# A change to a kernel

A Trainium2 kernel in raw Bass. Each change is traced through the code before it is run; then its result is given, and at the end why.

## The inputs

From the reference program:

~~~python
D_MODEL = 1024
BATCH = 1
SEQ = 512
DEPTH = 1
N_ATTN_HEADS = 8
ATTN_HEAD_DIM = 64
ATTN_WIDTH = N_ATTN_HEADS * ATTN_HEAD_DIM
MOBA_BLOCK = 256
MOBA_TOPK = 3
MOBA_QCHUNK = 64
ROPE_THETA = 10000.0
N_MLSTM_HEADS = 4
MLSTM_HEAD_DIM = 128
MLSTM_WIDTH = N_MLSTM_HEADS * MLSTM_HEAD_DIM
MLSTM_CHUNK = 64
MLSTM_CONV = 4
D_FF = 2816
FFN_CONV = 3
D_IN = 3 * ATTN_WIDTH + 4 * MLSTM_WIDTH + 2 * N_MLSTM_HEADS + 2 * D_MODEL
EPS = 1e-6
NEG = -1e30
kernel_name = "hybrid_moba_mlstm_convglu_block"
_drawn_inputs = setup_inputs
def setup_inputs(seed: int = 0) -> dict:
    key = jax.random.key(seed)
    ks = jax.random.split(key, 16)
    def nrm(k, shape, scale):
        return jax.random.normal(k, shape, jnp.float32) * scale
    x = nrm(ks[0], (BATCH, SEQ, D_MODEL), 1.0)
    positions = jnp.broadcast_to(jnp.arange(SEQ, dtype=jnp.int32), (BATCH, SEQ))
    return {
        "x": x,
        "positions": positions,
        "norm_mix_g": 1.0 + nrm(ks[1], (DEPTH, D_MODEL), 0.02),
        "w_in": nrm(ks[2], (DEPTH, D_MODEL, D_IN), D_MODEL ** -0.5),
        "conv_mlstm": nrm(ks[3], (DEPTH, MLSTM_CONV, 2 * MLSTM_WIDTH), MLSTM_CONV ** -0.5),
        "i_bias": nrm(ks[4], (DEPTH, N_MLSTM_HEADS), 0.1),
        "f_bias": 3.0 + nrm(ks[5], (DEPTH, N_MLSTM_HEADS), 0.5),
        "mlstm_norm_g": 1.0 + nrm(ks[6], (DEPTH, MLSTM_WIDTH), 0.02),
        "w_branch_attn": nrm(ks[7], (DEPTH, ATTN_WIDTH, D_MODEL), ATTN_WIDTH ** -0.5),
        "w_branch_mlstm": nrm(ks[8], (DEPTH, MLSTM_WIDTH, D_MODEL), MLSTM_WIDTH ** -0.5),
        "w_out": nrm(ks[9], (DEPTH, D_MODEL, D_MODEL), D_MODEL ** -0.5),
        "norm_ffn_g": 1.0 + nrm(ks[10], (DEPTH, D_MODEL), 0.02),
        "w_up": nrm(ks[11], (DEPTH, D_MODEL, 2 * D_FF), D_MODEL ** -0.5),
        "conv_ffn": nrm(ks[12], (DEPTH, FFN_CONV, 2 * D_FF), FFN_CONV ** -0.5),
        "w_down": nrm(ks[13], (DEPTH, D_FF, D_MODEL), D_FF ** -0.5),
        "norm_final_g": 1.0 + nrm(ks[14], (D_MODEL,), 0.02),
    }
def setup_inputs(seed=0):
    import zlib
    import numpy as np
    out = dict(_drawn_inputs(seed))
    spreads = {}
    factors = {'norm_mix_g': 4.526,
     'i_bias': 8.0,
     'mlstm_norm_g': 8.0,
     'norm_ffn_g': 4.043,
     'norm_final_g': 2.876}
    for name, (base, spread) in spreads.items():
        noise = np.random.default_rng([zlib.crc32(name.encode()), seed]).standard_normal(out[name].shape)
        drawn = base * np.exp(spread * noise) if base else spread * noise
        out[name] = __import__('jax').numpy.asarray(drawn.astype(out[name].dtype))
    for name, factor in factors.items():
        out[name] = (out[name] * factor).astype(out[name].dtype)
    return out
~~~

## The kernel

This version passes the check below. Parts that the changes do not touch are left out, as marked.

~~~python
from contextlib import ExitStack
import numpy as np
import concourse.bass as bass
from concourse import mybir
P = 128
F32 = mybir.dt.float32
F32R = mybir.dt.float32r
BF16 = mybir.dt.bfloat16
I32 = mybir.dt.int32
ALU = mybir.AluOpType
ACT = mybir.ActivationFunctionType
AX_X = mybir.AxisListType.X
SEQ, D = 512, 1024
NT = SEQ // P
KT = D // P
AH, AD = 8, 64
MH, MD = 4, 128
BW = 512
FF = 2816
NF = FF // P
GROUP = (12, 10)
EPS = 1e-6
NEG = -1e30
COL_IF = 7 * BW
# ... lines 25 to 27 left out
TWO_PI = 6.283185307179586
# ... lines 29 to 35 left out
MLS = 27
def split_12bit(value, parts):
    out = []
    for _ in range(parts):
# ... lines 40 to 44 left out
class BankPlan:
    def __init__(self):
        self.at, self.uses, self.fulls = {}, [0] * 8, [0] * 8
    def use(self, tag, bank, signals_full=True):
        self.fulls[bank] += signals_full
        self.at[tag] = (bank, self.uses[bank], self.fulls[bank])
        self.uses[bank] += 1
def plan_banks():
    plan = BankPlan()
# ... lines 54 to 56 left out
    for c in range(NBLK):
# ... lines 58 to 67 left out
        if 0 <= c - ATT - 1 < 16:
            for e in range(2):
                plan.use(("probT", c - ATT - 1, e), 4 + e)
        if 0 <= c - ATT - 2 < 16 and (c - ATT - 2) % 4 == 0:
            plan.use(("attn", (c - ATT - 2) // 4), 6, signals_full=False)
        if 0 <= c - ATT - 6 <= 12 and (c - ATT - 6) % 4 == 0:
            plan.use(("attnT", (c - ATT - 6) // 4), 7)
        if 0 <= c - MLS < 8:
            if (c - MLS) % 2 == 0:
                plan.use(("decay", (c - MLS) // 2), 6)
            for e in range(2):
# ... lines 79 to 86 stand in the diff
        plan.use(tag, ring % 4)
        ring += 1
    for n in range(4):
        ring_use(("y", n, 0))
# ... lines 91 to 111 left out
def build(nc, x, positions, norm_mix_g, w_in, conv_mlstm, i_bias, f_bias, mlstm_norm_g, w_branch_attn,
          w_branch_mlstm, w_out, norm_ffn_g, w_up, conv_ffn, w_down, norm_final_g, inv_freq, out):
    plan = plan_banks().at
    x_v = x.rearrange("b (t p) d -> p (b t) d", p=P)
    out_v = out.rearrange("b (t p) d -> p (b t) d", p=P)
    w_in2 = w_in[0].rearrange("(k p) c -> p k c", p=P)
# ... lines 118 to 123 left out
    with ctx:
        base = [-(-nc.sbuf_base // 64) * 64]
        ctx.enter_context(nc.sbuf_tensor("arena", [P, (nc.sbuf_usable_end - base[0] - 64) // 4], F32))
# ... lines 127 to 131 left out
        def place(name, shape, dt, at):
            return nc.alloc_sbuf_tensor_at(name, shape, dt, offset=at)
# ... lines 134 to 139 left out
        out_sb = place("out_sb", [P, NT, D], F32, at_h)
        gF = place("gF", [P, D], F32, at_h + 16384)
# ... lines 142 to 144 left out
        o_sig = place("o_sig", [P, NT, BW], F32, at_x)
# ... lines 146 to 148 left out
        cv = place("cv", [P, 2, 2, SEQ], F32, at_x)
        sil = place("sil", [P, 2, SEQ], F32, at_x + 8192)
# ... lines 151 to 153 left out
        hmT_hi = place("hmT_hi", [P, 4, SEQ], F32R, at_a)
        hmT_lo = place("hmT_lo", [P, 4, SEQ], F32R, at_a + 8192)
        x2 = place("x2", [P, NT, D], F32, at_a)
# ... lines 157 to 177 left out
        wif_hi = place("wif_hi", [P, KT, P], F32R, at_e)
        wif_lo = place("wif_lo", [P, KT, P], F32R, at_e + 4096)
# ... lines 180 to 184 left out
        act_lo = place("act_lo", [P, GROUP[0], SEQ], F32R, at_b + GROUP[0] * SEQ * 4)
        assert at_b + 2 * GROUP[0] * SEQ * 4 <= at_e + 8256
        def small(name, shape, dt):
            n = 4 if dt != BF16 else 2
# ... lines 189 to 213 stand in the diff
        seed_i = small("seed_i", [P, 4], I32)
        rstd = small("rstd", [P, 4], F32)
        newt = small("newt", [P, 4], F32)
        nmax = small("nmax", [P, 2, 2], F32)
        rsum = small("rsum", [P, 2, AH], F32)
        rinv = small("rinv", [P, AH], F32)
# ... lines 220 to 226 stand in the diff
            return par_a[:, 16 + 8 * j + c:17 + 8 * j + c]
        def tap_f(j, c):
            if j == 2:
                return par_a[:, bass.ds(52 + c, 1)]
            return par_b[:, bass.ds(2 * NF * j + c, 1)]
        ps = ctx.enter_context(nc.psum_tensor("ps", [P, 8, 512], F32))
        def sem(name):
            return ctx.enter_context(nc.semaphore(name))
        bank_full = [sem(f"bank_full{b}") for b in range(8)]
        bank_free = [sem(f"bank_free{b}") for b in range(8)]
        raw_loaded = [sem(f"raw_loaded{i}") for i in range(2)]
        hi_ready, lo_ready = sem("hi_ready"), sem("lo_ready")
        x_loaded = [sem(f"x_loaded{t}") for t in range(NT)]
        x_again = sem("x_again")
        params_loaded, conv_loaded = sem("params_loaded"), sem("conv_loaded")
        pos_loaded, bias_loaded, wif_loaded = sem("pos_loaded"), sem("bias_loaded"), sem("wif_loaded")
        gf_loaded, out_stored = sem("gf_loaded"), sem("out_stored")
        consts = sem("consts")
        wif_zeroed, wif_hi_ready, wif_ready = sem("wif_zeroed"), sem("wif_hi_ready"), sem("wif_ready")
        stage_T, params_ready = sem("stage_T"), sem("params_ready")
        sumsq_ready, diag_ready, h_hi_ready, hT_ready = sem("sumsq_ready"), sem("diag_ready"), sem("h_hi_ready"), sem("hT_ready")
        angles_ready, trig_ready = sem("angles_ready"), sem("trig_ready")
        rope_done = sem("rope_done")
        f_row, f_abs, f_ln, rows_ready, expm_ready = sem("f_row"), sem("f_abs"), sem("f_ln"), sem("rows_ready"), sem("expm_ready")
        max_ready, pv_done, tok_ready, at_hi_ready, atT_ready = (
            sem("max_ready"), sem("pv_done"), sem("tok_ready"), sem("at_hi_ready"), sem("atT_ready"))
        conv_tap, conv_tanh, conv_done = sem("conv_tap"), sem("conv_tanh"), sem("conv_done")
        ones_col = sem("ones_col")
        o_tanh, o_ready = sem("o_tanh"), sem("o_ready")
        em_ready, decay_ready, hm_raw, hm_sq, hm_ready = (
            sem("em_ready"), sem("decay_ready"), sem("hm_raw"), sem("hm_sq"), sem("hm_ready"))
        hm_hi_ready, hmT_ready = sem("hm_hi_ready"), sem("hmT_ready")
        m32_ready, mrg_hi_ready, mrg_ready = sem("m32_ready"), sem("mrg_hi_ready"), sem("mrg_ready")
        glu_tap, glu_silu, glu_prod, glu_hi, act_ready = (
# ... lines 261 to 266 stand in the diff
            eng.wait_ge(bank_full[bank], full)
        def wait_freed(eng, tag):
            bank, k, _ = plan[tag]
            eng.wait_ge(bank_free[bank], k + 1)
        def wait_bank(eng, tag):
            bank, k, _ = plan[tag]
            if k:
                eng.wait_ge(bank_free[bank], k)
        def B(tag):
            return ps[:, plan[tag][0], :]
# ... lines 277 to 280 left out
        class Steps:
            def __init__(self, eng, s):
                self.eng, self.s, self.n = eng, s, 0
            def mark(self, ins):
                ins.then_inc(self.s, 1)
                self.n = self.n + 1
                return self.n
            def link(self, ins):
                self.eng.wait_ge(self.s, self.mark(ins))
# ... lines 290 to 294 left out
        def wait_slot(eng, n):
# ... lines 296 to 304 left out
            for g in range(2):
# ... lines 306 to 312 left out
                if m == last:
                    wait_full(eng, ("down", g, 3, 1))
# ... lines 315 to 317 left out
        def _(sp):
            def load(n, parts, wait=True):
                if n >= 2 and wait:
                    sp.wait_ge(lo_ready, n - 1)
                for k, (src, shape) in enumerate(parts):
                    dst = raw[:, n % 2, k * 1024:(k + 1) * 1024].rearrange("p (k c) -> p k c", k=shape)
                    sp.dma_start(dst, src).then_inc(raw_loaded[n % 2], 16)
# ... lines 325 to 330 left out
            sp.dma_start(x_sb[:, 0, :], x_v[:, 0, :]).then_inc(x_loaded[0], 16)
            load(0, rect(w_in2, 0, 0, BW))
            sp.dma_start(stg_a[16:48, :], conv_mlstm[0].rearrange("j (c p) -> (j c) p", p=P)).then_inc(params_loaded, 16)
            sp.dma_start(stg_a[48:52, :], mlstm_norm_g[0].rearrange("(k p) -> k p", p=P)).then_inc(params_loaded, 16)
            sp.dma_start(stg_a[52:96, :], conv_ffn[0, 2].rearrange("(c p) -> c p", p=P)).then_inc(params_loaded, 16)
            for t in range(1, NT):
                sp.dma_start(x_sb[:, t, :], x_v[:, t, :]).then_inc(x_loaded[t], 16)
# ... lines 338 to 350 left out
            unit(U_O1, w_out2, BW)
            for g in range(2):
                with sp.Fori(0, GROUP[g] // 2) as it:
                    for j in range(2):
                        n = N_UP[g] + j
                        sp.wait_ge(lo_ready, 2 * it + (n - 1))
                        col = (2 * it + (g * GROUP[0] + j)) * P
                        for s in range(2):
                            dst = raw[:, n % 2, s * 1024:(s + 1) * 1024].rearrange("p (k c) -> p k c", k=KT)
                            sp.dma_start(dst, w_up2[:, :, bass.ds(col + s * FF, P)]).then_inc(raw_loaded[n % 2], 16)
# ... lines 361 to 370 stand in the diff
            pool.dma_start(pos_i[:, :], positions.rearrange("o (t p) -> p (o t)", p=P),
                           allow_slow_non_contiguous=True).then_inc(pos_loaded, 16)
            pool.dma_start(invf[:, :], inv_freq[0].partition_broadcast(P)).then_inc(pos_loaded, 16)
            steps.link(pool.memset(ident[:, :], 0.0))
# ... lines 375 to 394 stand in the diff
            steps.link(pool.tensor_tensor(ang.rearrange("p (t c) -> p t c", t=NT),
                                   pos_f[:, :].unsqueeze(2).to_broadcast([P, NT, 32]),
                                   invf[:, :].unsqueeze(1).to_broadcast([P, NT, 32]), ALU.mult))
            steps.link(pool.tensor_scalar(t0, ang, 4097.0, None, ALU.mult))
            steps.link(pool.tensor_tensor(t1, t0, ang, ALU.subtract))
            steps.link(pool.tensor_tensor(a_hi, t0, t1, ALU.subtract))
            steps.link(pool.tensor_tensor(a_lo, ang, a_hi, ALU.subtract))
            c1, c2, c3, c4 = split_12bit(1.0 / TWO_PI, 4)
            steps.link(pool.tensor_scalar(acc, a_hi, c4, None, ALU.mult))
            for part, c in ((a_lo, c3), (a_hi, c3), (a_lo, c2)):
                steps.link(pool.tensor_scalar(t0, part, c, None, ALU.mult))
                steps.link(pool.tensor_tensor(acc, acc, t0, ALU.add))
            for part, c in ((a_lo, c1), (a_hi, c2), (a_hi, c1)):
                steps.link(pool.tensor_scalar(t0, part, c, None, ALU.mult))
                steps.link(pool.tensor_scalar(t1, t0, ROUND, -ROUND, ALU.add, ALU.add))
                steps.link(pool.tensor_tensor(t0, t0, t1, ALU.subtract))
                steps.link(pool.tensor_tensor(acc, acc, t0, ALU.add))
            for dst, shift in ((trig[:, 1, :], 0.25), (acc, 0.0)):
                steps.link(pool.tensor_scalar(t0, acc, shift, None, ALU.add))
                steps.link(pool.tensor_scalar(t1, t0, ROUND, -ROUND, ALU.add, ALU.add))
                steps.link(pool.tensor_tensor(t0, t0, t1, ALU.subtract))
                ins = pool.tensor_scalar(dst, t0, -0.4999999, 0.4999999, ALU.max, ALU.min)
                if shift:
# ... lines 418 to 423 stand in the diff
            pool.dma_start(x2[:, :, :], x_v).then_inc(x_again, 16)
            wait_full(pool, ("up", NF - 1, 1))
            pool.dma_start(gF[:, :], norm_final_g.partition_broadcast(P)).then_inc(gf_loaded, 16)
        @block.scalar
        def _(act):
            steps = Steps(act, act_step)
            act.dma_start(stg_a[0:8, :], norm_mix_g[0].rearrange("(k p) -> k p", p=P)).then_inc(params_loaded, 16)
            act.dma_start(stg_a[8:16, :], norm_ffn_g[0].rearrange("(k p) -> k p", p=P)).then_inc(params_loaded, 16)
            def split_hi(n):
                act.wait_ge(raw_loaded[n % 2], 32 * (n // 2 + 1))
                wait_slot(act, n)
                act.activation(w_hi[:, n % 4, :], raw[:, n % 2, :], ACT.Copy).then_inc(hi_ready, 1)
            def norm_square(stage, t):
# ... lines 437 to 445 left out
                act.activation(sq[:, :], src[:, t, :], ACT.Square,
                               accum_out=ss[:, t:t + 1]).then_inc(sumsq_ready, 1)
            def norm_hi(stage, t):
                for j in range(2):
                    wait_freed(act, (f"norm{stage}", t, j))
                    act.activation(hT_hi[:, 4 * j:4 * j + 4, t * P:(t + 1) * P], h32[:, t % 2, j, :, :],
                                   ACT.Copy).then_inc(h_hi_ready, 1)
# ... lines 453 to 461 left out
            def attn_exp(g):
                i, hp = g // 4, g % 4
                n = (i + 1) * P
                act.wait_ge(max_ready, g + 1)
                for e in range(2):
# ... lines 467 to 471 left out
                    act.activation(prob[:, e, 0:n], B(("score", g, e))[:, 0:n], ACT.Exp, bias=nmax[:, g % 2, e:e + 1],
                                   accum_out=rsum[:, i % 2, h:h + 1]).then_inc(freesem(("score", g, e)), 1)
# ... lines 474 to 479 left out
            def mlstm_exp(g):
                i, hp = g // 2, g % 2
# ... lines 482 to 498 left out
            for c in range(NBLK):
# ... lines 500 to 502 left out
                if c == 0:
                    act.wait_ge(angles_ready, 1)
                    act.activation(cosT[:, :, :], trig[:, 1, :].rearrange("p (t c) -> p t c", t=NT), ACT.Sin, scale=TWO_PI)
                    act.activation(sinT[:, :, 0, :], trig[:, 0, :].rearrange("p (t c) -> p t c", t=NT), ACT.Sin,
                                   scale=-TWO_PI)
                    act.activation(sinT[:, :, 1, :], trig[:, 0, :].rearrange("p (t c) -> p t c", t=NT), ACT.Sin,
                                   scale=TWO_PI).then_inc(trig_ready, 1)
                if c == 1:
                    norm_hi(1, 3)
                if c == 2:
                    act.wait_ge(wif_loaded, 16)
                    act.wait_ge(wif_zeroed, 1)
                    act.activation(wif_hi[:, :, 0:4], wif_raw[:, :, 0:4], ACT.Copy)
                    act.activation(wif_hi[:, :, 32:36], wif_raw[:, :, 4:8], ACT.Copy).then_inc(wif_hi_ready, 1)
                if 12 <= c < 20:
# ... lines 518 to 521 left out
                    act.activation(cacc[:, m % 2, :], B(tag), ACT.Copy, scale=tap_m(3, m)).then_inc(conv_tap, 1)
# ... lines 523 to 525 left out
                elif 20 <= c < 24:
# ... lines 527 to 529 left out
                    act.activation(vm[:, c - 20, :, 0:MD], B(tag).rearrange("p (h d) -> p h d", h=MH),
                                   ACT.Copy).then_inc(freesem(tag), 1)
                elif 24 <= c < 28:
                    wait_full(act, tag)
                    act.activation(o_sig[:, c - 24, :], B(tag), ACT.Tanh, scale=0.5).then_inc(freesem(tag), 1)
# ... lines 535 to 537 left out
                elif c >= 28:
                    wait_full(act, tag)
                    dst = (gate_a0, gate_m, gate_a1)[(c - 28) // 4]
                    act.activation(dst[:, c % 4, :], B(tag), ACT.Tanh, scale=0.5).then_inc(freesem(tag), 1)
                if 2 <= c <= 9:
# ... lines 543 to 546 left out
                    act.activation(dst, B(rt).rearrange("p (h t) -> p h t", h=4), ACT.Copy,
                                   scale=0.125 if r < NT else 1.0).then_inc(freesem(rt), 1)
                if c == 8:
                    act.wait_ge(bias_loaded, 32)
                    wait_full(act, ("gates_if",))
                    act.activation(rows[:, 0, :], ps[32:36, 4, :], ACT.Identity, bias=bias_if[32:36, :]).then_inc(f_row, 1)
                    act.activation(rows[:, 3, :], ps[0:4, 4, :], ACT.Identity, bias=bias_if[0:4, :]).then_inc(bank_free[4], 1)
# ... lines 554 to 563 left out
                if 0 <= c - ATT - 6 <= 12 and (c - ATT - 6) % 4 == 0:
                    i = (c - ATT - 6) // 4
                    wait_full(act, ("attnT", i))
                    act.activation(atT_hi[:, :, i * P:(i + 1) * P],
                                   B(("attnT", i)).rearrange("p (k t) -> p k t", k=4), ACT.Copy).then_inc(at_hi_ready, 1)
                if 12 <= c < 20:
                    m = c - 12
                    wait_freed(act, tag)
# ... lines 572 to 581 stand in the diff
                    act.wait_ge(hm_raw, g + 1)
                    if g >= 1:
# ... lines 584 to 590 stand in the diff
                act.wait_ge(m32_ready, n + 1)
                dst = (mrg_hi0, mrg_hi1)[n // 4]
                act.activation(dst[:, n % 4, :], prob[:, n % 2, :], ACT.Copy, scale=0.5).then_inc(mrg_hi_ready, 1)
            for n in range(4):
# ... lines 595 to 599 left out
            for m in range(4):
# ... lines 601 to 603 left out
                act.activation(gate_m[:, m, :], B(("gate", m)), ACT.Tanh, scale=0.5).then_inc(freesem(("gate", m)), 1)
# ... lines 605 to 620 left out
            def glu(g, f, n, bank_at, it):
                f0 = g * GROUP[0]
                for s in range(2):
                    bank, _, full = plan[("up", f, s)]
# ... lines 625 to 627 left out
                    act.activation(cv[:, f % 2, s, :], ps[:, bank, :], ACT.Copy,
                                   scale=tap_f(2, 4 * it + (f + NF * s))).then_inc(glu_tap, 1)
                m = n + 4
                act.wait_ge(raw_loaded[m % 2], 32 * (m // 2 + 1) + 64 * it)
                act.activation(w_hi[:, m % 4, :], raw[:, m % 2, :], ACT.Copy).then_inc(hi_ready, 1)
                bank, k, _ = plan[("up", f, 0)]
# ... lines 634 to 636 left out
                act.activation(sil[:, f % 2, :], cv[:, f % 2, 0, :], ACT.Silu).then_inc(glu_silu, 1)
                act.wait_ge(glu_prod, 4 * it + (f + 1))
                act.activation(act_hi[:, bass.ds(4 * it + (f - f0), 1), :], sil[:, f % 2:f % 2 + 1, :],
                               ACT.Copy).then_inc(glu_hi, 1)
# ... lines 641 to 652 left out
                    glu(g, f0 + j, n0 + j, None, 0)
                for d in range(GROUP[g] // 2):
                    if N_DOWN[g] + d + 4 < N_LOADS:
                        split_hi(N_DOWN[g] + d + 4)
# ... lines 657 to 664 stand in the diff
            link, mark = steps.link, steps.mark
            def split_lo(n):
                dve.wait_ge(hi_ready, n + 1)
                dve.tensor_tensor(w_lo[:, n % 4, :], raw[:, n % 2, :], w_hi[:, n % 4, :].bitcast(F32),
                                  ALU.subtract).then_inc(lo_ready, 1)
            def rsqrt(sums, count, cols):
                v, y, t = var[:, 0:cols], rstd[:, 0:cols], newt[:, 0:cols]
                link(dve.tensor_scalar(v, sums, 1.0 / count, EPS, ALU.mult, ALU.add))
                link(dve.tensor_scalar(seed_i[:, 0:cols], v.bitcast(I32), 1, None, ALU.logical_shift_right))
                link(dve.tensor_scalar(y.bitcast(I32), seed_i[:, 0:cols], -1.0, float(0x5F3759DF), ALU.mult, ALU.add))
                for _ in range(3):
                    link(dve.scalar_tensor_tensor(t, y, -0.5, y, ALU.mult, ALU.mult))
                    link(dve.tensor_tensor(t, t, v, ALU.mult))
                    link(dve.scalar_tensor_tensor(y, t, 1.5, y, ALU.add, ALU.mult))
            def norm_diag(stage, first, count):
                dve.wait_ge(sumsq_ready, 4 * (stage - 1) + first + count)
                rsqrt(ss[:, first:first + count], D, count)
                for i in range(count):
                    dve.tensor_scalar(diag[:, first + i, :], ident[:, :], rstd[:, i:i + 1], None,
                                      ALU.mult).then_inc(diag_ready, 1)
            def norm_gain(stage, t):
                gT = g1T if stage == 1 else g2T
                for j in range(2):
                    tag = (f"norm{stage}", t, j)
                    wait_full(dve, tag)
                    if stage == 1 and t == 0 and j == 0:
                        dve.wait_ge(params_ready, 1)
                    dve.tensor_tensor(h32[:, t % 2, j, :, :], B(tag).rearrange("p (k t) -> p k t", k=4),
                                      gT[:, 4 * j:4 * j + 4].unsqueeze(2).to_broadcast([P, 4, P]),
                                      ALU.mult).then_inc(freesem(tag), 1)
            def norm_lo(stage, t):
                for j in range(2):
                    dve.wait_ge(h_hi_ready, 8 * (stage - 1) + 2 * t + j + 1)
                    sl = slice(t * P, (t + 1) * P)
                    dve.tensor_tensor(hT_lo[:, 4 * j:4 * j + 4, sl], h32[:, t % 2, j, :, :],
                                      hT_hi[:, 4 * j:4 * j + 4, sl].bitcast(F32), ALU.subtract).then_inc(hT_ready, 1)
            dve.wait_ge(consts, 1)
# ... lines 702 to 709 stand in the diff
            norm_gain(1, 1)
            norm_lo(1, 1)
            norm_diag(1, 2, 2)
            norm_gain(1, 2)
            norm_lo(1, 2)
            dve.wait_ge(stage_T, 2)
            dve.tensor_copy(par_b[:, :], ps[:, 7, 0:88]).then_inc(params_ready, 1)
            def rope(c):
# ... lines 718 to 723 left out
                dve.tensor_tensor(rp[:, b, 0, :].rearrange("p (h c) -> p h c", c=32),
                                  B(tag).rearrange("p (h c) -> p h c", c=32), cb, ALU.mult)
                for s in range(2):
                    sb = sinT[:, t, s, :].unsqueeze(1).to_broadcast([P, AH, 32])
                    ins = dve.tensor_tensor(m2[:, :, s, :], src[:, :, 1 - s, :], sb, ALU.mult)
                ins.then_inc(freesem(tag), 1)
                wait_freed(dve, tag)
                if c >= 2:
                    wait_full(dve, ("rope", c - 2))
                dve.tensor_tensor(qr[:, b, :], rp[:, b, 0, :], rp[:, b, 1, :], ALU.add).then_inc(rope_done, 1)
# ... lines 734 to 739 stand in the diff
                link(dve.scalar_tensor_tensor(r(0), r(0), 0.0, r(1), ALU.min, ALU.subtract))
                for t in range(NT):
                    n = mark(dve.tensor_tensor_scan(seg(2, t), ones_r[:, :], seg(0, t), 0.0, ALU.mult, ALU.add))
                dve.wait_ge(dve_step, n)
                wait_freed(dve, ("gates_if",))
                for t in range(NT):
                    n = mark(dve.tensor_tensor(seg(4 + t, t), seg(3, t), seg(2, t), ALU.subtract))
# ... lines 747 to 755 left out
                dve.scalar_tensor_tensor(r(0), r(1), -1.0, r(2), ALU.mult, ALU.subtract).then_inc(rows_ready, 1)
            def attn_max(g):
# ... lines 758 to 760 left out
                dve.reduce_max(nmax[:, g % 2, :], ps[:, 2:4, 0:n], axis=AX_X, negate=True).then_inc(max_ready, 1)
# ... lines 762 to 767 left out
            def attn_out(i):
# ... lines 769 to 774 left out
                dve.tensor_tensor(tok_a[:, i % 2, :].rearrange("p (h d) -> p h d", h=AH),
                                  B(tag).rearrange("p (h d) -> p h d", h=AH),
                                  rinv[:, :].unsqueeze(2).to_broadcast([P, AH, AD]), ALU.mult).then_inc(freesem(tag), 1)
            def decay_mask(i):
# ... lines 779 to 784 left out
                ins = dve.tensor_tensor(em[:, 0, :].rearrange("p (h t) -> p h t", h=MH),
# ... lines 786 to 788 left out
            def mlstm_scores(g):
                i = g // 2
                n = (i + 1) * P
                for e in range(2):
# ... lines 793 to 795 left out
                    dve.scalar_tensor_tensor(prob[:, e, 0:n], B(tag)[:, 0:n], 0.25 * MD ** -0.5, prob[:, e, 0:n],
                                             ALU.mult, ALU.mult).then_inc(freesem(tag), 1)
            def mlstm_out(g):
                i, hp, tag = g // 2, g % 2, ("mnum", g)
                wait_full(dve, tag)
                num = B(tag)[:, 0:2 * (MD + 1)].rearrange("p (e d) -> p e d", e=2)
                if g == 0:
                    dve.wait_ge(expm_ready, 1)
                link(dve.tensor_scalar(dinv[:, :].unsqueeze(2), num[:, :, MD:MD + 1], -1.0, None, ALU.mult))
# ... lines 805 to 813 stand in the diff
                dve.nop().then_inc(hm_raw, 1)
            def mlstm_norm(i):
                dve.wait_ge(hm_sq, 2 * i + 2)
                rsqrt(ss[:, 4:8], MD, 4)
# ... lines 818 to 835 stand in the diff
                if c == 0:
                    dve.wait_ge(trig_ready, 1)
                if c == 1:
                    norm_gain(1, 3)
# ... lines 840 to 842 left out
                if c == 3:
                    dve.wait_ge(wif_hi_ready, 1)
                    dve.tensor_tensor(wif_lo[:, :, 0:4], wif_raw[:, :, 0:4], wif_hi[:, :, 0:4].bitcast(F32), ALU.subtract)
# ... lines 846 to 849 left out
                if 12 <= c < 20:
# ... lines 851 to 853 left out
                    for sh in (1, 2, 3):
                        ins = dve.scalar_tensor_tensor(a[:, sh:], B(tag)[:, 0:SEQ - sh], tap_m(3 - sh, m), a[:, sh:],
# ... lines 856 to 867 left out
                if 12 <= c < 20:
# ... lines 869 to 871 left out
                    dve.scalar_tensor_tensor(dst, cth[:, m % 2, :], 1.0, cacc[:, m % 2, :], ALU.add,
                                             ALU.mult).then_inc(conv_done, 1)
                if 0 <= c - ATT - 5 <= 12 and (c - ATT - 5) % 4 == 0:
                    attn_out((c - ATT - 5) // 4)
                if 0 <= c - ATT - 6 <= 12 and (c - ATT - 6) % 4 == 0:
                    i = (c - ATT - 6) // 4
                    dve.wait_ge(at_hi_ready, i + 1)
                    sl = slice(i * P, (i + 1) * P)
                    dve.tensor_tensor(atT_lo[:, :, sl], B(("attnT", i)).rearrange("p (k t) -> p k t", k=4),
                                      atT_hi[:, :, sl].bitcast(F32), ALU.subtract).then_inc(freesem(("attnT", i)), 1)
                if 0 <= c - MLS < 8:
# ... lines 883 to 890 stand in the diff
                        mlstm_norm((c - MLS - 1) // 2)
                if c % 2 == 0:
                    split_lo(c // 2 + 2)
            def merge(n):
# ... lines 895 to 899 left out
                for s, gt in ((0, ga), (1, gate_m[:, n % 4, :])):
# ... lines 901 to 903 left out
                    dve.scalar_tensor_tensor(dst, gt, 1.0, B(tag), ALU.add, ALU.mult).then_inc(freesem(tag), 1)
                wait_freed(dve, ("y", n, 0))
                wait_freed(dve, ("y", n, 1))
                dve.tensor_tensor(prob[:, n % 2, :], prob[:, n % 2, :], probT[:, n % 2, :], ALU.add).then_inc(m32_ready, 1)
                dve.wait_ge(mrg_hi_ready, n + 1)
                hi, lo = ((mrg_hi0, mrg_lo0), (mrg_hi1, mrg_lo1))[n // 4]
                dve.scalar_tensor_tensor(lo[:, n % 4, :], prob[:, n % 2, :], 0.5, hi[:, n % 4, :].bitcast(F32),
                                         ALU.mult, ALU.subtract).then_inc(mrg_ready, 1)
# ... lines 912 to 924 left out
            def residual(t, n):
# ... lines 926 to 929 left out
                sl = x2[:, t, n * 512:(n + 1) * 512]
                dve.tensor_tensor(sl, B(tag), sl, ALU.add).then_inc(freesem(tag), 1)
# ... lines 932 to 946 left out
            def glu(g, f, n, it, step):
                f0 = g * GROUP[0]
                banks = [plan[("up", f, s)] for s in range(2)]
                for sh in (1, 2):
                    for s in range(2):
# ... lines 952 to 956 left out
                        ins = dve.scalar_tensor_tensor(a[:, sh:], ps[:, banks[s][0], 0:SEQ - sh],
# ... lines 958 to 966 left out
                dve.tensor_tensor(sil[:, f % 2, :], sil[:, f % 2, :], cv[:, f % 2, 1, :], ALU.mult).then_inc(glu_prod, 1)
                dve.wait_ge(glu_hi, 4 * it + (f + 1))
                sl = bass.ds(4 * it + (f - f0), 1)
                dve.tensor_tensor(act_lo[:, sl, :], sil[:, f % 2:f % 2 + 1, :], act_hi[:, sl, :].bitcast(F32),
                                  ALU.subtract).then_inc(act_ready, 1)
            for g in range(2):
# ... lines 973 to 990 left out
                for t in range(NT):
                    for n in range(2):
                        tag = ("down", g, t, n)
                        wait_full(dve, tag)
                        sl = x2[:, t, n * 512:(n + 1) * 512]
                        if g == 1:
                            wait_freed(dve, ("down", 0, t, n))
                        else:
# ... lines 999 to 1010 stand in the diff
        def _(pe):
            def mm3(dst, l_hi, l_lo, r_hi, r_lo, start, stop):
                pe.matmul(dst, l_hi, r_hi, start=start, stop=False)
# ... lines 1014 to 1018 left out
            def token_block(tag, u, t, src=None, halfway=()):
                wait_bank(pe, tag)
                for k in range(KT):
# ... lines 1022 to 1032 left out
                    if src is None:
                        sl = slice(t * P, (t + 1) * P)
# ... lines 1035 to 1039 left out
            def feature_block(tag, u, m):
                wait_bank(pe, tag)
                for k in range(KT):
# ... lines 1043 to 1046 left out
                    sl = slice(m * P, (m + 1) * P)
                    ins = mm3(B(tag), wh[:, k % 4, sl], wl[:, k % 4, sl], hT_hi[:, k, :], hT_lo[:, k, :],
                              k == 0, k == KT - 1)
                ins.then_inc(fullsem(tag), 1)
            def norm_T(stage, t):
                src = x_sb if stage == 1 else x2
                pe.wait_ge(diag_ready, 4 * (stage - 1) + t + 1)
                for j in range(2):
                    tag = (f"norm{stage}", t, j)
                    wait_bank(pe, tag)
                    for k in range(4):
                        ins = pe.matmul(B(tag)[:, k * P:(k + 1) * P], src[:, t, (4 * j + k) * P:(4 * j + k + 1) * P],
# ... lines 1059 to 1074 stand in the diff
                    tag = ("score", g, e)
                    wait_bank(pe, tag)
                    rows64 = slice(64 * e, 64 * e + 64)
                    pe.matmul(B(tag)[:, 0:n], qT[rows64, hp, i * P:(i + 1) * P], kT[rows64, hp, 0:n],
                              start=True, stop=False)
                    pe.matmul(B(tag)[:, i * P:n], ident_b[:, :], mask_ts[:, :], start=False,
# ... lines 1081 to 1090 left out
            def prob_v(g):
                i, hp = g // 4, g % 4
# ... lines 1093 to 1110 left out
            def m_score(g):
                i, hp = g // 2, g % 2
# ... lines 1113 to 1128 left out
            def m_num(g):
                i, hp, tag = g // 2, g % 2, ("mnum", g)
# ... lines 1131 to 1135 left out
                for e in range(2):
                    h = 2 * hp + e
# ... lines 1138 to 1140 left out
                                        vm[:, j, h, :], start=(j == 0), stop=(j == i))
                ins.then_inc(fullsem(tag), 1)
            def m_T(i):
                tag = ("mT", i)
# ... lines 1145 to 1151 stand in the diff
                tag = ("block", c)
                if u in (U_QM, U_KM, U_GA0, U_GM0, U_GA1):
                    feature_block(tag, u, m)
                else:
# ... lines 1156 to 1173 left out
                if c == 11:
# ... lines 1175 to 1182 left out
                    for i in range(NT):
                        ins = pe.transpose(B(ci)[:, at:at + 4], rows[:, 0, i * P:(i + 1) * P], ident[0:4, 0:4])
# ... lines 1185 to 1189 left out
                    prob_T(c - ATT - 1)
                if 0 <= c - ATT - 2 < 16:
                    prob_v(c - ATT - 2)
                if 0 <= c - ATT - 6 <= 12 and (c - ATT - 6) % 4 == 0:
# ... lines 1194 to 1201 stand in the diff
                m = n % 4
                for s, (src_hi, src_lo) in enumerate(((atT_hi, atT_lo), (hmT_hi, hmT_lo))):
                    tag = ("y", n, s)
                    wait_bank(pe, tag)
# ... lines 1206 to 1212 left out
                    sl = slice(m * P, (m + 1) * P)
# ... lines 1214 to 1222 left out
            def merged(k, t):
                hi, lo = ((mrg_hi0, mrg_lo0), (mrg_hi1, mrg_lo1))[k // 4]
                sl = slice(t * P, (t + 1) * P)
# ... lines 1226 to 1232 left out
            def up(f, n, it):
                pe.wait_ge(lo_ready, 4 * it + (n + 1))
                for s in range(2):
                    bank, k0, _ = plan[("up", f, s)]
# ... lines 1237 to 1264 left out
            for g in range(2):
# ... lines 1266 to 1278 left out
                def down(d, t, c):
# ... lines 1280 to 1283 left out
                    sl, cs = slice(t * P, (t + 1) * P), slice(c * 512, (c + 1) * 512)
# ... lines 1285 to 1324 left out
~~~

## The check

Each version is built for the chip and then run in the instruction-level simulator with its race detector on. The run must end, and the outputs must be finite and agree with the reference within bounds. A version can fail by a data race, a semaphore race, a deadlock, NaN or inf, wrong values, a read of memory that it has not written, or a refusal by the build. The simulator fills memory that was never written with NaN and refuses most reads of bytes that still belong to an earlier tile.

## Change 1, to the kernel above

~~~diff
--- before.py
+++ after.py
@@ -79,8 +79,8 @@
                 plan.use(("mscore", c - MLS, e), 2 + e)
         if 0 <= c - MLS - 1 < 8:
             plan.use(("mnum", c - MLS - 1), 4 + (c - MLS - 1) % 2)
-        if 0 <= c - MLS - 3 <= 6 and (c - MLS - 3) % 2 == 0:
-            plan.use(("mT", (c - MLS - 3) // 2), 7)
+        if 0 <= c - MLS - 4 <= 6 and (c - MLS - 4) % 2 == 0:
+            plan.use(("mT", (c - MLS - 4) // 2), 7)
     ring = 0
     def ring_use(tag):
         nonlocal ring
@@ -189,25 +189,26 @@
             for s in shape[1:]:
                 n *= s
             return place(name, shape, dt, region(n))
+        at_p = base[0]
         prob = small("prob", [P, 2, SEQ], F32)
+        wif_raw = place("wif_raw", [P, KT, 8], F32, at_p)
+        pos_i = place("pos_i", [P, NT], I32, at_p + 256)
+        pos_f = place("pos_f", [P, NT], F32, at_p + 288)
+        invf = place("invf", [P, 32], F32, at_p + 320)
+        ones_r = place("ones_r", [4, P], F32, at_p + 512)
         probT = small("probT", [P, 2, SEQ], F32)
         em = probT
         ident = small("ident", [P, P], F32)
         ident_b = small("ident_b", [P, P], BF16)
         mask_ts = small("mask_ts", [P, P], BF16)
         mask_st = small("mask_st", [P, P], F32)
-        ones_r = small("ones_r", [4, P], F32)
         neg_m = small("neg_m", [4, SEQ], F32)
         gcol = small("gcol", [P, 56], F32)
         expm = small("expm", [P, 16], F32)
         par_a = small("par_a", [P, 96], F32)
         par_b = small("par_b", [P, 88], F32)
-        wif_raw = small("wif_raw", [P, KT, 8], F32)
         stg_a = place("stg_a", [96, P], F32, at_d + 4096)
         stg_b = place("stg_b", [88, P], F32, at_d + 4608)
-        pos_i = small("pos_i", [P, NT], I32)
-        pos_f = small("pos_f", [P, NT], F32)
-        invf = small("invf", [P, 32], F32)
         bias_if = small("bias_if", [36, 1], F32)
         ss = small("ss", [P, 16], F32)
         var = small("var", [P, 4], F32)
@@ -220,7 +221,10 @@
         den = small("den", [P, 2], F32)
         dinv = small("dinv", [P, 2], F32)
         carry = small("carry", [4, NT], F32)
-        junk = small("junk", [P, 2, P], F32)
+        junk = small("junk", [P, 2, P], BF16)
+        h_odd = small("h_odd", [P, BW], F32)
+        def h_tok(i):
+            return (em[:, 1, :], h_odd[:, :])[i % 2]
         g1T, g2T = par_a[:, 0:8], par_a[:, 8:16]
         mgT = par_a[:, 48:52]
         def tap_m(j, c):
@@ -261,6 +265,7 @@
             sem("glu_tap"), sem("glu_silu"), sem("glu_prod"), sem("glu_hi"), sem("act_ready"))
         down_used = sem("down_used")
         final_sq, out_ready = sem("final_sq"), sem("out_ready")
+        last_gain, last_rstd, last_ready = sem("last_gain"), sem("last_rstd"), sem("last_ready")
         dve_step, act_step, pool_step = sem("dve_step"), sem("act_step"), sem("pool_step")
         def wait_full(eng, tag):
             bank, _, full = plan[tag]
@@ -361,10 +366,14 @@
                 for d in range(GROUP[g] // 2):
                     k0 = g * GROUP[0] + 2 * d
                     load(N_DOWN[g] + d, [(w_dn[:, k0 + i:k0 + i + 1, :], 1) for i in range(2)])
-            for t in range(NT):
+            for t in range(NT - 1):
                 sp.wait_ge(out_ready, t + 1)
                 sp.dma_start(out_v[:, t, :], out_sb[:, t, :]).then_inc(out_stored, 16)
-            sp.wait_ge(out_stored, 16 * NT)
+            sp.wait_ge(out_ready, NT)
+            sp.dma_start(out_v[:, NT - 1, 512:], out_sb[:, NT - 1, 512:]).then_inc(out_stored, 16)
+            sp.wait_ge(last_ready, 1)
+            sp.dma_start(out_v[:, NT - 1, 0:512], out_sb[:, NT - 1, 0:512]).then_inc(out_stored, 16)
+            sp.wait_ge(out_stored, 16 * (NT + 1))
         @block.gpsimd
         def _(pool):
             steps = Steps(pool, pool_step)
@@ -375,20 +384,6 @@
             pool.affine_select(out=ident[:, :], in_=ident[:, :], compare_op=ALU.not_equal, fill=1.0, base=0,
                                pattern=[[-1, P]], channel_multiplier=1).then_inc(consts, 1)
             pool.dma_start(stg_b[:, :], conv_ffn[0, 0:2].rearrange("j (c p) -> (j c) p", p=P)).then_inc(conv_loaded, 16)
-            pool.dma_start(bias_if[0:4, :], i_bias.rearrange("o h -> h o")).then_inc(bias_loaded, 16)
-            pool.dma_start(bias_if[32:36, :], f_bias.rearrange("o h -> h o")).then_inc(bias_loaded, 16)
-            pool.dma_start(wif_raw[:, :, :], w_in2[:, :, COL_IF:COL_IF + 8]).then_inc(wif_loaded, 16)
-            pool.memset(wif_hi[:, :, :].bitcast(F32), 0.0)
-            pool.memset(wif_lo[:, :, :].bitcast(F32), 0.0).then_inc(wif_zeroed, 1)
-            pool.memset(mask_ts[:, :], 0.0)
-            pool.memset(mask_st[:, :], 0.0)
-            pool.wait_ge(consts, 1)
-            steps.link(pool.tensor_copy(ident_b[:, :], ident[:, :]))
-            steps.link(pool.affine_select(out=mask_ts[:, :], in_=mask_ts[:, :], compare_op=ALU.is_ge, fill=NEG,
-                                          base=0, pattern=[[-1, P]], channel_multiplier=1))
-            steps.link(pool.affine_select(out=mask_st[:, :], in_=mask_st[:, :], compare_op=ALU.is_ge, fill=NEG,
-                                          base=0, pattern=[[1, P]], channel_multiplier=-1))
-            pool.memset(ones_r[:, :], 1.0).then_inc(consts, 1)
             ang, a_hi, a_lo, acc, t0, t1 = (trig[:, s, :] for s in (2, 3, 4, 0, 5, 6))
             pool.wait_ge(pos_loaded, 32)
             steps.link(pool.tensor_copy(pos_f[:, :], pos_i[:, :]))
@@ -418,6 +413,20 @@
                     steps.link(ins)
                 else:
                     ins.then_inc(angles_ready, 1)
+            pool.dma_start(bias_if[0:4, :], i_bias.rearrange("o h -> h o")).then_inc(bias_loaded, 16)
+            pool.dma_start(bias_if[32:36, :], f_bias.rearrange("o h -> h o")).then_inc(bias_loaded, 16)
+            pool.dma_start(wif_raw[:, :, :], w_in2[:, :, COL_IF:COL_IF + 8]).then_inc(wif_loaded, 16)
+            pool.memset(wif_hi[:, :, :].bitcast(F32), 0.0)
+            pool.memset(wif_lo[:, :, :].bitcast(F32), 0.0).then_inc(wif_zeroed, 1)
+            pool.memset(mask_ts[:, :], 0.0)
+            pool.memset(mask_st[:, :], 0.0)
+            pool.wait_ge(consts, 1)
+            steps.link(pool.tensor_copy(ident_b[:, :], ident[:, :]))
+            steps.link(pool.affine_select(out=mask_ts[:, :], in_=mask_ts[:, :], compare_op=ALU.is_ge, fill=NEG,
+                                          base=0, pattern=[[-1, P]], channel_multiplier=1))
+            steps.link(pool.affine_select(out=mask_st[:, :], in_=mask_st[:, :], compare_op=ALU.is_ge, fill=NEG,
+                                          base=0, pattern=[[1, P]], channel_multiplier=-1))
+            pool.memset(ones_r[:, :], 1.0).then_inc(consts, 1)
             pool.wait_ge(conv_done, 8)
             pool.memset(vm[:, :, :, MD:MD + 1], 1.0).then_inc(ones_col, 1)
             wait_full(pool, ("y", 7, 1))
@@ -572,10 +581,10 @@
                     act.activation(cth[:, m % 2, :], cacc[:, m % 2, :], ACT.Tanh, scale=0.5).then_inc(conv_tanh, 1)
                 if 0 <= c - MLS < 8:
                     mlstm_exp(c - MLS)
-                if 0 <= c - MLS - 3 <= 6 and (c - MLS - 3) % 2 == 0:
-                    i = (c - MLS - 3) // 2
+                if 0 <= c - MLS - 4 <= 6 and (c - MLS - 4) % 2 == 0:
+                    i = (c - MLS - 4) // 2
                     wait_freed(act, ("mT", i))
-                    act.activation(hmT_hi[:, :, i * P:(i + 1) * P], em[:, 1, :].rearrange("p (k t) -> p k t", k=4),
+                    act.activation(hmT_hi[:, :, i * P:(i + 1) * P], h_tok(i).rearrange("p (k t) -> p k t", k=4),
                                    ACT.Copy).then_inc(hm_hi_ready, 1)
                 if 0 <= c - MLS - 1 < 8:
                     g = c - MLS - 1
@@ -584,7 +593,7 @@
                         act.wait_ge(hm_sq, g)
                     for e in range(2):
                         h = 2 * (g % 2) + e
-                        ins = act.activation(junk[:, e, :], em[:, 1, h * P:(h + 1) * P], ACT.Square,
+                        ins = act.activation(junk[:, e, :], h_tok(g // 2)[:, h * P:(h + 1) * P], ACT.Square,
                                              accum_out=ss[:, 4 + h:5 + h])
                     ins.then_inc(hm_sq, 1)
             def merge_hi(n):
@@ -657,8 +666,11 @@
             for t in range(NT):
                 for n in range(2):
                     wait_freed(act, ("down", 1, t, n))
-                act.activation(cv[:, :, t % 2, :], x2[:, t, :].rearrange("p (a b) -> p a b", a=2), ACT.Square,
-                               accum_out=ss[:, t:t + 1]).then_inc(final_sq, 1)
+                    act.activation(cv[:, n, t % 2, :], x2[:, t, n * 512:(n + 1) * 512], ACT.Square,
+                                   accum_out=ss[:, 2 * t + n:2 * t + n + 1]).then_inc(final_sq, 1)
+            act.wait_ge(last_rstd, 1)
+            act.wait_ge(last_gain, 1)
+            act.activation(out_sb[:, NT - 1, 512:], sil[:, 0, :], ACT.Copy, scale=rstd[:, 0:1]).then_inc(out_ready, 1)
         @block.vector
         def _(dve):
             steps = Steps(dve, dve_step)
@@ -702,8 +714,8 @@
             norm_diag(1, 0, 1)
             dve.wait_ge(stage_T, 1)
             dve.tensor_copy(par_a[:, :], ps[:, 6, 0:96]).then_inc(params_ready, 1)
+            norm_gain(1, 0)
             split_lo(0)
-            norm_gain(1, 0)
             norm_lo(1, 0)
             norm_diag(1, 1, 1)
             split_lo(1)
@@ -734,6 +746,7 @@
             def if_rows():
                 r = lambda k: rows[:, k, :]
                 seg = lambda k, t: rows[:, k, t * P:(t + 1) * P]
+                dve.wait_ge(consts, 2)
                 dve.wait_ge(f_row, 1)
                 dve.scalar_tensor_tensor(r(1), r(0), -1.0, r(0), ALU.mult, ALU.max).then_inc(f_abs, 1)
                 dve.wait_ge(f_ln, 1)
@@ -805,9 +818,9 @@
                 link(dve.tensor_tensor(den[:, :].unsqueeze(2), num[:, :, MD:MD + 1], dinv[:, :].unsqueeze(2), ALU.max))
                 link(dve.tensor_tensor(den[:, :], den[:, :], expm[:, 4 * i + 2 * hp:4 * i + 2 * hp + 2], ALU.max))
                 link(dve.reciprocal(dinv[:, :], den[:, :]))
-                if hp == 0 and i >= 1:
-                    dve.wait_ge(hm_hi_ready, i)
-                mark(dve.tensor_tensor(em[:, 1, 256 * hp:256 * hp + 256].rearrange("p (e d) -> p e d", e=2),
+                if hp == 0 and i >= 2:
+                    dve.wait_ge(hm_hi_ready, i - 1)
+                mark(dve.tensor_tensor(h_tok(i)[:, 256 * hp:256 * hp + 256].rearrange("p (e d) -> p e d", e=2),
                                        num[:, :, 0:MD], dinv[:, :].unsqueeze(2).to_broadcast([P, 2, MD]), ALU.mult))
                 dve.wait_ge(dve_step, steps.n)
                 dve.nop().then_inc(freesem(tag), 1)
@@ -818,18 +831,18 @@
                 dve.wait_ge(o_ready, i + 1)
                 for h in range(MH):
                     sl = slice(h * P, (h + 1) * P)
-                    ins = dve.scalar_tensor_tensor(em[:, 1, sl], em[:, 1, sl], rstd[:, h:h + 1], o_sig[:, i, sl],
+                    ins = dve.scalar_tensor_tensor(h_tok(i)[:, sl], h_tok(i)[:, sl], rstd[:, h:h + 1], o_sig[:, i, sl],
                                                    ALU.mult, ALU.mult)
                 ins.then_inc(hm_ready, 1)
             def mlstm_gain(i):
                 tag = ("mT", i)
                 wait_full(dve, tag)
-                dve.tensor_tensor(em[:, 1, :].rearrange("p (k t) -> p k t", k=4),
+                dve.tensor_tensor(h_tok(i).rearrange("p (k t) -> p k t", k=4),
                                   B(tag).rearrange("p (k t) -> p k t", k=4),
                                   mgT.unsqueeze(2).to_broadcast([P, 4, P]), ALU.mult).then_inc(freesem(tag), 1)
                 dve.wait_ge(hm_hi_ready, i + 1)
                 sl = slice(i * P, (i + 1) * P)
-                dve.tensor_tensor(hmT_lo[:, :, sl], em[:, 1, :].rearrange("p (k t) -> p k t", k=4),
+                dve.tensor_tensor(hmT_lo[:, :, sl], h_tok(i).rearrange("p (k t) -> p k t", k=4),
                                   hmT_hi[:, :, sl].bitcast(F32), ALU.subtract).then_inc(hmT_ready, 1)
             for c in range(NBLK):
                 tag = ("block", c)
@@ -883,8 +896,8 @@
                     if (c - MLS) % 2 == 0:
                         decay_mask((c - MLS) // 2)
                     mlstm_scores(c - MLS)
-                if 0 <= c - MLS - 3 <= 6 and (c - MLS - 3) % 2 == 0:
-                    mlstm_gain((c - MLS - 3) // 2)
+                if 0 <= c - MLS - 4 <= 6 and (c - MLS - 4) % 2 == 0:
+                    mlstm_gain((c - MLS - 4) // 2)
                 if 0 <= c - MLS - 1 < 8:
                     mlstm_out(c - MLS - 1)
                     if (c - MLS - 1) % 2 == 1:
@@ -999,12 +1012,18 @@
                             wait_freed(dve, ("out", t, n))
                         dve.tensor_tensor(sl, B(tag), sl, ALU.add).then_inc(freesem(tag), 1)
                     if g == 1:
-                        dve.wait_ge(final_sq, t + 1)
-                        rsqrt(ss[:, t:t + 1], D, 1)
                         if t == 0:
                             dve.wait_ge(gf_loaded, 16)
-                        dve.scalar_tensor_tensor(out_sb[:, t, :], x2[:, t, :], rstd[:, 0:1], gF[:, :], ALU.mult,
-                                                 ALU.mult).then_inc(out_ready, 1)
+                        if t == NT - 1:
+                            dve.tensor_tensor(sil[:, 0, :], x2[:, t, 512:], gF[:, 512:], ALU.mult).then_inc(last_gain, 1)
+                        dve.wait_ge(final_sq, 2 * t + 2)
+                        link(dve.tensor_tensor(ss[:, 8 + t:9 + t], ss[:, 2 * t:2 * t + 1], ss[:, 2 * t + 1:2 * t + 2], ALU.add))
+                        rsqrt(ss[:, 8 + t:9 + t], D, 1)
+                        if t == NT - 1:
+                            dve.nop().then_inc(last_rstd, 1)
+                        half = slice(0, 512) if t == NT - 1 else slice(0, D)
+                        dve.scalar_tensor_tensor(out_sb[:, t, half], x2[:, t, half], rstd[:, 0:1], gF[:, half], ALU.mult,
+                                                 ALU.mult).then_inc(last_ready if t == NT - 1 else out_ready, 1)
                 if g == 0:
                     split_lo(N_DOWN[0] + GROUP[0] // 2 + 3)
         @block.tensor
@@ -1059,16 +1078,20 @@
                                         diag[:, t, :], start=True, stop=True)
                     ins.then_inc(fullsem(tag), 1)
             pe.wait_ge(consts, 1)
+            for _ in range(8):
+                pe.matmul(ps[:, 0, 0:P], ident[:, :], ident[:, :], start=True, stop=True)
             pe.wait_ge(params_loaded, 80)
             pe.transpose(ps[:, 6, 0:96], stg_a[:, :], ident[0:96, 0:96]).then_inc(stage_T, 1)
             norm_T(1, 0)
             pe.wait_ge(conv_loaded, 16)
             pe.transpose(ps[:, 7, 0:88], stg_b[:, :], ident[0:88, 0:88]).then_inc(stage_T, 1)
-            pe.wait_ge(consts, 2)
+            for _ in range(12):
+                pe.matmul(ps[:, 0, 0:P], ident[:, :], ident[:, :], start=True, stop=True)
             def score(g):
                 i, hp = g // 4, g % 4
                 n = (i + 1) * P
                 if g == 0:
+                    pe.wait_ge(consts, 2)
                     wait_freed(pe, ("rope", 6))
                     wait_freed(pe, ("rope", 7))
                 for e in range(2):
@@ -1145,7 +1168,7 @@
                 wait_bank(pe, tag)
                 pe.wait_ge(hm_ready, i + 1)
                 for k in range(4):
-                    ins = pe.transpose(B(tag)[:, k * P:(k + 1) * P], em[:, 1, k * P:(k + 1) * P], ident[:, :])
+                    ins = pe.transpose(B(tag)[:, k * P:(k + 1) * P], h_tok(i)[:, k * P:(k + 1) * P], ident[:, :])
                 ins.then_inc(fullsem(tag), 1)
             for c in range(NBLK):
                 u, m = c // 4, c % 4
@@ -1194,8 +1217,8 @@
                     attn_T((c - ATT - 6) // 4)
                 if 0 <= c - MLS < 8:
                     m_score(c - MLS)
-                if 0 <= c - MLS - 3 <= 6 and (c - MLS - 3) % 2 == 0:
-                    m_T((c - MLS - 3) // 2)
+                if 0 <= c - MLS - 4 <= 6 and (c - MLS - 4) % 2 == 0:
+                    m_T((c - MLS - 4) // 2)
                 if 0 <= c - MLS - 1 < 8:
                     m_num(c - MLS - 1)
             def branches(u, n):
~~~

### Trace

1. The hunks in order.
   - Plan: `mT` (bank 7) moves from offset 3 to offset 4.
   - Placement: `wif_raw`, `pos_i`, `pos_f`, `invf` and `ones_r` now lie on `prob`. `junk` becomes BF16, and `h_odd` and `h_tok` are new.
   - Semaphores: `last_gain`, `last_rstd`, `last_ready`.
   - SP: the last output tile is stored in two halves.
   - Pool: the loads, memsets and masks move behind the angle work.
   - ACT: `hmT_hi` is written one trip later, squares read `h_tok`, and the final squares go per half into `ss` 0..7, followed by a scaled copy.
   - DVE: `norm_gain(1, 0)` precedes `split_lo(0)`; `consts` 2 is awaited in `if_rows`; `h_tok` is used in out, norm and gain; the tail is new.
   - PE: 8 and 12 dummy matmuls go to bank 0, the `consts` 2 wait moves into `score`, and `m_T` is shifted.

2. Plan. With MLS = 27, `mT` i = 0..3 falls at c = 31, 33, 35, 37. The gate destinations `(c - 28) // 4` cover three units, so the loop reaches c = 39 and i = 3 fits. Plan, PE, ACT and DVE all use the same new condition. The `attnT` use precedes the `mT` use in both plan and PE order, so the bank 7 counts agree.

3. Placement on `prob` (4096 bytes). `wif_raw` takes bytes 0..255, `pos_i` 256..271, `pos_f` 288..303, `invf` 320..447, `ones_r` 512..1023. None of the five overlaps another. Could `prob` be written before they are last read? `wif_raw` is read by ACT at c = 2 and DVE at c = 3, and `ones_r` by the scans in `if_rows`, which are followed by `dve.wait_ge(dve_step, n)`. The first `prob` write is in `attn_exp(0)`, behind `act.wait_ge(max_ready, g + 1)`. That increment comes from DVE's `attn_max(0)`. The call sites of `if_rows` and `attn_max` are left out, but scores need ropes 6 and 7, whose ACT copies end at c = 9, while the gate rows are taken at c = 8. The printed lines show no conflict.

4. Space. `h_odd` adds 2048 bytes. `junk` gives back 512, `ones_r` 512, `wif_raw` 256, and the three position tensors at least 160. Growth is about 0.6 KiB and the total cannot be formed.

5. Pool order. Every moved instruction depends only on Pool itself or on DMA. `wif_zeroed`, `wif_loaded` and `bias_loaded` are still awaited by ACT, and `wif_hi_ready` leads DVE to `wif_lo`. `consts` reaches 2 after `ones_r` is set. The scans read `ones_r` behind the new `dve.wait_ge(consts, 2)`; PE uses `ident_b` and `mask_ts` behind the moved wait in `score`. Pool waits on none of these engines here, so no cycle forms.

6. Dummy matmuls. They read `ident` after `pe.wait_ge(consts, 1)` and write `ps[:, 0, 0:P]` with `start=True`. The next bank 0 group also comes from PE, and matmuls complete in program order. The second batch follows `norm_T(1, 0)`, so bank 0 would be unsafe if that norm used it; the plan lines naming the norm banks are left out, and this stays undecided.

7. DVE start. `norm_gain(1, 0)` needs the norm banks and `params_ready`, whose copy comes just before it. `split_lo(0)` needs `hi_ready` from ACT. Nothing printed in `norm_gain` needs `lo_ready`, and PE's `norm_T(1, 0)` waits on `diag_ready`. No cycle is seen.

8. `h_tok`. i = 0 and 2 use `em[:, 1]`; i = 1 and 3 use `h_odd`. For i = 2, `mlstm_out(4)` runs at c = 32 and waits `hm_hi_ready` 1, which is `hmT_hi` of i = 0. DVE's own last read, in `mlstm_gain(0)`, was issued at c = 31. For i = 3, `mlstm_out(6)` at c = 34 waits for 2 and `mlstm_gain(1)` sits at c = 33. PE's transposes of the old contents precede the gain through `wait_full`. Squares of group g wait `hm_raw` g + 1, and the norm waits `hm_sq` 2i + 2. `m_T(0)` at c = 31 needs `hm_ready` 1, issued at c = 29. None of these dependencies runs forward in c, and no cycle appears. BF16 `junk` is only a discarded output; the sum stays in F32 `ss`.

9. Final squares. ACT waits `("down", 1, t, n)` freed, writes `ss[:, 2t+n]` and increments `final_sq`. DVE waits 2t + 2: 2, 4, 6, 8. The sums land in columns 8..11 of 16. The destination `cv[:, n, t % 2, :]` has 512 elements, matching its source. The add of halves is linked, and `rsqrt` links each of its instructions.

10. Tail stores. `out_ready` gets three increments from DVE (t = 0..2) and a fourth from ACT, which waits on `last_rstd`; DVE raises that after linked steps later than the t = 2 output. SP then waits `last_ready` before the other half, and the total 16 × 5 matches five stores.

11. The new gain product at g = 1, t = 3. DVE's instructions in order are:
   - n = 1: `wait_full`, then `wait_freed(dve, ("down", 0, t, n))`, then `dve.tensor_tensor(sl, B(tag), sl, ALU.add).then_inc(freesem(tag), 1)`, which writes `x2[:, 3, 512:1024]`.
   - `if t == 0: dve.wait_ge(gf_loaded, 16)` is not taken at t = 3.
   - `dve.tensor_tensor(sil[:, 0, :], x2[:, t, 512:], gF[:, 512:], ALU.mult)` reads those same 512 columns.

   Does any wait sit between the write and the read? The wait before the add names the group 0 tag, not this add. The one that would cover it is `dve.wait_ge(final_sq, 2 * t + 2)`, since ACT increments only after `wait_freed` on this very add. That wait stands after the product.

12. Can DVE queue order close it? The Trainium skill's VectorE page says that the pipeline drain does not make a same-engine read-after-write safe; it measured the last columns read stale with no semaphore between two consecutive instructions. The kernel guards such pairs elsewhere: `wait_freed(dve, tag)` before `qr` reads `rp`, and `wait_freed(dve, ("y", n, 0))` before the `prob` and `probT` sum. The old tail waited `final_sq` before reading `x2`. The suspicion of step 11 therefore stands: an unordered write and read of `x2[:, 3, 512:]`.

13. The other accesses of the product. `sil[:, 0, :]` was last used by f = 20, whose ACT read DVE awaited through `glu_hi`. `gF` was awaited at t = 0. ACT reads `sil` after `last_gain` and `rstd` after `last_rstd`. These close.

14. Ranking. The missing wait before the gain product is in the straight path, is passed on every schedule and concerns exactly the bytes just written. The bank 0 dummies and the unseen space total are only possibilities. The forecast is a data race on `x2` between DVE's last residual add and the new product.

Verdict before the run: it fails with a data race (chance of passing: 5 in 100).

### Result

The version failed with a data race.

~~~text
RaceCondition: Single-core race (core 0)
READ(x2_68) without proper synchronization with prior op WRITE(x2_68) which is DVE instruction #684, but this READ is only synchronized with DVE instructions through #681.
Prior Instruction I-3150 : DVE TensorTensor wait:S[bank_free7]>=16 out=[dt.float32@x2_68_set+3584:[[4096, 128], [1, 512]]] in=[dt.float32@ps_set+3584:[[4096, 128], [1, 512]], dt.float32@x2_68_set+3584:[[4096, 128], [1, 512]]] op=AluOpType.add  update:S[bank_free7]++1
Current Instruction I-3151 : DVE TensorTensor out=[dt.float32@sil_63_set:[[1024, 128], [1, 512]]] in=[dt.float32@x2_68_set+3584:[[4096, 128], [1, 512]], dt.float32@gF_55_set+512:[[1024, 128], [1, 512]]] op=AluOpType.mult  update:S[last_gain]++1
~~~

## Trying a fix

Steps 11 and 12 found it. DVE write #684 is I-3150, the add into `x2[:, 3, 512:]` (`x2` offset 3584) from bank 7. The reader, I-3151, is the gain product into `sil`, synchronized only through #681. I-3150's `bank_free7>=16` belongs to group 0's tag, so the product needs a wait for the add's own increment.

~~~diff
--- before.py
+++ after.py
@@ -1016,4 +1016,5 @@
                             dve.wait_ge(gf_loaded, 16)
                         if t == NT - 1:
+                            wait_freed(dve, ("down", 1, t, 1))
                             dve.tensor_tensor(sil[:, 0, :], x2[:, t, 512:], gF[:, 512:], ALU.mult).then_inc(last_gain, 1)
                         dve.wait_ge(final_sq, 2 * t + 2)
~~~

The new wait counts the increment that the add of `("down", 1, 3, 1)` itself makes, so the product starts after `x2[:, 3, 512:]` is written. DVE issued that add already, so no deadlock arises, and the product still precedes the `final_sq` wait. DVE's later reads of `x2` stand behind `final_sq`. What remains is a fault hidden in the few tail instructions after this one, such as the shared `out_ready` count, or wrong values; both look unlikely. Chance of passing: 90 in 100.

The patched version passed the check.

The run confirms that the one added wait closes the reported race, and the check found no second fault in the tail behind it. The patched version was not run on a chip. The patch cures the fault: the wait names the add's own increment. It gives up only starting the product before that add has completed; the split tail stays, with the product ahead of `final_sq`.

## Why change 1 failed

The deciding rule is on the VectorE page: DVE program order alone does not make a read-after-write safe; a semaphore wait on the write's completion does. Before the change, `final_sq` stood between the add and DVE's read.

On a chip the hazard is of the kind the page describes, but its measured tile case is a reader that starts in the tail of the written tile. This product starts at the first written column, and that case is not run, so harm is unclear.

The trace in hindsight. Steps 11 and 12 decided it, and both hold: step 11 found the exact write and read, and step 12 ruled out queue order as protection. The recounts agree: five stores give 80, `final_sq` is awaited at 2, 4, 6 and 8, and the growth is 2048 − 512 − 512 − 256 − 160 = 608 bytes before any rounding by the unprinted `region`. Steps 3, 4 and 6 left doubts on unprinted lines: the first use of `prob`, the total space, and the dummy matmuls in bank 0. The patched version keeps all three, so the check accepts them; on a chip they are not run.

To carry over. When an instruction is added or moved ahead of a wait that used to stand between a write and its reads, check that some wait covering that write's completion still precedes it, even when the write and the read are on the same engine.
